# A change to a kernel

A Trainium2 kernel in Tile for eight cores. Each change is traced through the code before it is run; then its result is given, and at the end why.

## The inputs

From the reference program:

~~~python
D_MODEL = 1024
BATCH = 1
SEQ = 256
DEPTH = 2
CHUNK = 64
Q_BLOCK = 128
D_FF = 2816
EPS = 1e-6
MLA_HEADS = 8
MLA_NOPE = 64
MLA_ROPE = 32
MLA_QK = MLA_NOPE + MLA_ROPE
MLA_V = 64
Q_LORA = 256
KV_LORA = 128
ROPE_BASE = 10000.0
RWKV_HEADS = 8
RWKV_HEAD = 64
RWKV_W = RWKV_HEADS * RWKV_HEAD
DECAY_LORA = 64
A_LORA = 64
GATE_LORA = 160
GN_EPS = 64e-5
MLA_W = MLA_HEADS * MLA_V
MIX_W = MLA_W + RWKV_W
MLA_IN = Q_LORA + KV_LORA + MLA_ROPE
RWKV_SIZES = (RWKV_W, DECAY_LORA, RWKV_W, RWKV_W, A_LORA, GATE_LORA)
RWKV_IN = sum(RWKV_SIZES)
N_IN = MLA_IN + RWKV_IN
kernel_name = 'hybrid_mla_rwkv7_macaron_encoder'
f32 = jnp.float32
_drawn_inputs = setup_float32
def setup_float32(seed: int = 0) -> dict:
    key = jax.random.key(0)
    ks = jax.random.split(key, 40)
    cnt = [0]
    L = DEPTH
    def nxt():
        kk = ks[cnt[0]]
        cnt[0] += 1
        return kk
    def nrm(shape, scale):
        return jax.random.normal(nxt(), shape, jnp.float32) * scale
    def gain(shape):
        return 1.0 + nrm(shape, 0.05)
    def unif(shape, lo, hi):
        return jax.random.uniform(nxt(), shape, jnp.float32, lo, hi)
    return {
        'x': nrm((BATCH, SEQ, D_MODEL), 1.0),
        'ffn1_norm': gain((L, D_MODEL)),
        'ffn1_w_gate': nrm((L, D_MODEL, D_FF), D_MODEL ** -0.5),
        'ffn1_w_up': nrm((L, D_MODEL, D_FF), D_MODEL ** -0.5),
        'ffn1_w_down': nrm((L, D_FF, D_MODEL), D_FF ** -0.5),
        'mix_norm': gain((L, D_MODEL)),
        'w_in': nrm((L, D_MODEL, N_IN), D_MODEL ** -0.5),
        'q_lat_norm': gain((L, Q_LORA)),
        'w_q_up': nrm((L, Q_LORA, MLA_HEADS * MLA_QK), Q_LORA ** -0.5),
        'kv_lat_norm': gain((L, KV_LORA)),
        'w_kv_up': nrm((L, KV_LORA, MLA_HEADS * (MLA_NOPE + MLA_V)), KV_LORA ** -0.5),
        'q_norm': gain((L, MLA_QK)),
        'k_norm': gain((L, MLA_QK)),
        'shift_mu': unif((L, RWKV_IN), 0.0, 1.0),
        'w0': unif((L, RWKV_W), -4.0, 0.0),
        'w2': nrm((L, DECAY_LORA, RWKV_W), 0.5 * DECAY_LORA ** -0.5),
        'a0': nrm((L, RWKV_W), 0.1),
        'a2': nrm((L, A_LORA, RWKV_W), A_LORA ** -0.5),
        'g2': nrm((L, GATE_LORA, RWKV_W), GATE_LORA ** -0.5),
        'k_k': 0.85 + nrm((L, RWKV_W), 0.05),
        'k_a': gain((L, RWKV_W)),
        'r_k': nrm((L, RWKV_HEADS, RWKV_HEAD), 0.1),
        'gn_gain': gain((L, RWKV_W)),
        'gn_bias': nrm((L, RWKV_W), 0.02),
        'out_norm_mla': gain((L, MLA_W)),
        'out_norm_rwkv': gain((L, RWKV_W)),
        'w_out': nrm((L, MIX_W, D_MODEL), MIX_W ** -0.5),
        'ffn2_norm': gain((L, D_MODEL)),
        'ffn2_w_gate': nrm((L, D_MODEL, D_FF), D_MODEL ** -0.5),
        'ffn2_w_up': nrm((L, D_MODEL, D_FF), D_MODEL ** -0.5),
        'ffn2_w_down': nrm((L, D_FF, D_MODEL), D_FF ** -0.5),
    }
def setup_float32(seed=0):
    import zlib
    import numpy as np
    out = dict(_drawn_inputs(seed))
    spreads = {}
    factors = {'k_k': 2.86, 'gn_bias': 3.239, 'ffn2_norm': 2.701}
    for name, (base, spread) in spreads.items():
        noise = np.random.default_rng([zlib.crc32(name.encode()), seed]).standard_normal(out[name].shape)
        drawn = base * np.exp(spread * noise) if base else spread * noise
        out[name] = __import__('jax').numpy.asarray(drawn.astype(out[name].dtype))
    for name, factor in factors.items():
        out[name] = (out[name] * factor).astype(out[name].dtype)
    return out
def setup_inputs():
    return {k: jnp.asarray(v).astype(jnp.bfloat16) for k, v in setup_float32(0).items()}
~~~

## The kernel

This version passes the check below. Parts that the changes do not touch are left out, as marked.

~~~python
import math
import ml_dtypes
import numpy as np
import concourse.bass as bass
from concourse import mybir
BF = mybir.dt.bfloat16
F32 = mybir.dt.float32
AF = mybir.ActivationFunctionType
OP = mybir.AluOpType
AX = mybir.AxisListType
ALL = ("core_a", "core_b", "hbm")
GROUPS = [list(range(8))]
L = 2
EPS = 1e-6
GN_EPS = 64e-5
KAPPA = 0.5 * math.exp(-0.5)
CENTER = 128 * KAPPA
LEVELS = (2, 4, 8, 16, 32, 64)
def input_shard_spec():
    last3 = (None, None, ALL)
    last2 = (None, ALL)
    spec = {n: last3 for n in (
        "ffn1_w_gate", "ffn1_w_up", "ffn1_w_down", "ffn2_w_gate", "ffn2_w_up", "ffn2_w_down",
        "w_q_up", "w_kv_up", "w2", "a2", "g2", "w_out")}
    spec.update({n: last2 for n in (
        "mix_norm", "ffn2_norm", "w0", "a0", "k_k", "k_a", "gn_gain", "gn_bias",
        "out_norm_mla", "out_norm_rwkv")})
    spec["r_k"] = (None, ALL, None)
    return spec
class Plan:
    HOP, DMA_IN, DMA_OUT = 0.16, 1.4, 0.8
    def __init__(self, tc):
        self.tc, self.slot = tc, {}
        self.free = {}
        self.wend, self.rend = {}, {}
        self.pipe = 0.0
        self.gap = 0.0
        self.last_load = 0.0
        self.mark, self.filler, self.tensor = None, None, tc.nc.tensor
        self.written = set()
    def queue(self, eng, key):
        plan = self
        class Queue:
            def __getattr__(self, name):
                fn = getattr(eng, name)
                def record(*a, **k):
                    return Op(plan, key, name, lambda: fn(*a, **k), list(a) + list(k.values()), k)
                return record
        return Queue()
    def send(self, cc, sem, dst, src):
        def fn():
            inc = cc.remote_dma_broadcast_einops(dst, src, remote_sem=sem, repeat="R p f -> S p R f")
            cc.wait_inc(sem, inc, acquire=[dst])
        return Op(self, "G", "send", fn, [dst, src], {})
    def key(self, ap):
        return self.slot.get(ap.name, ap.name)
    def begin(self, op):
        t = self.free.get(op.eng, 0.0)
        if any(n in self.slot and n not in self.written for n in op.names):
            return None
        for n in op.reads:
            if n in self.wend:
                e, k = self.wend[n]
                t = max(t, e + (op.near if k == op.eng else self.HOP))
        for n in op.writes:
            if n in self.wend:
                e, k = self.wend[n]
                if k != "dma" or op.kind != "dma_start":
                    t = max(t, e + (0.0 if k == op.eng else self.HOP))
            for k, e in self.rend.get(n, {}).items():
                t = max(t, e + (0.0 if k == op.eng else self.HOP))
        if op.paced:
            t = max(t, self.last_load + op.paced)
        return t
    def issue(self, op, t):
        if op.eng == "T" and op.warm is not None and self.filler is not None:
            t0 = self.free.get("T", 0.0)
            for n in op.writes:
                if n in self.wend:
                    t0 = max(t0, self.wend[n][0] + (0.0 if self.wend[n][1] == "T" else self.HOP))
                for k, e in self.rend.get(n, {}).items():
                    t0 = max(t0, e + (0.0 if k == "T" else self.HOP))
            o = op.warm
            cols = min(o.free_size(), 128)
            c = max(cols * 0.000513, 0.033)
            for _ in range(int((t - 0.1 - t0) * 0.9 / c)):
                self.tensor.matmul(o[:, 0:cols], lhsT=self.filler[:, 0:o.shape[0]], rhs=self.filler[:, 0:cols], start=True, stop=True)
        ins = op.fn()
        self.written.update(op.outs)
        end = t + op.cost
        self.free[op.eng] = end
        if op.kind == "dma_start":
            if op.paced:
                self.last_load = t
                if self.mark is not None:
                    self.tc.add_manual_dep(ins.ins, self.mark, mybir.DependencyInfo(
                        mybir.DependencyClass.Sync, mybir.DependencyReason.DATA), reason="pace")
            s = max(end + self.DMA_IN, self.pipe)
            self.pipe = s + op.move
            end = self.pipe + self.DMA_OUT
        elif op.kind == "send":
            s = max(end + 0.4, self.pipe)
            self.pipe = s + op.move
            end = self.pipe + 0.4
        elif op.eng == "V":
            self.mark = ins.ins.name
        k = op.eng if op.kind not in ("dma_start", "send") else "dma"
        for n in op.reads:
            r = self.rend.setdefault(n, {})
            r[k] = max(r.get(k, 0.0), end)
        for n in op.writes:
            self.wend[n] = (end, k)
        return ins
    def run(self, gens):
        class Thread:
            pass
        threads = []
        def add(gen, parent):
            th = Thread()
            th.gen, th.parent, th.kids, th.head, th.cond = gen, parent, 0, None, None
            th.lazy = parent.lazy if parent is not None else 0.0
            threads.append(th)
            return th
        def advance(th):
            while True:
                try:
                    v = next(th.gen)
                except StopIteration:
                    threads.remove(th)
                    if th.parent is not None:
                        th.parent.kids -= 1
                        if th.parent.kids == 0:
                            advance(th.parent)
                    return
                if isinstance(v, Op):
                    v.paced = self.gap if v.eng == "D" and getattr(th, "paces", False) else 0.0
                    th.head = v
                    return
                if v[0] == "pace":
                    self.gap, th.paces = v[1], True
                elif v[0] == "lazy":
                    th.lazy = v[1]
                elif v[0] == "until":
                    if not v[1]():
                        th.cond = v[1]
                        return
                elif v[0] == "spawn":
                    th.kids = len(v[1])
                    for k in [add(g, th) for g in v[1]]:
                        advance(k)
                    return
        for th in [add(g, None) for g in gens]:
            advance(th)
        while threads:
            for th in list(threads):
                if th.cond is not None and th.cond():
                    th.cond = None
                    advance(th)
            best, bt, bk = None, None, None
            for th in threads:
                if th.head is not None:
                    t = self.begin(th.head)
                    if t is not None and (bk is None or t + th.lazy < bk - 1e-9):
                        best, bt, bk = th, t, t + th.lazy
            assert best is not None, "threads wait for each other"
            op, best.head = best.head, None
            self.issue(op, bt)
            advance(best)
class Op:
    def __init__(self, plan, eng, kind, fn, args, kw):
        self.eng, self.kind, self.fn, self.paced = eng, kind, fn, 0.0
        aps = [a[:] if not hasattr(a, "space") and hasattr(a, "tensor") else a for a in args if hasattr(a, "rearrange")]
        outs = [kw["out"]] if "out" in kw else aps[:1]
        if "accum_out" in kw:
            outs.append(kw["accum_out"])
        ins = [a for a in aps if all(a is not o for o in outs)]
        self.writes = [plan.key(a) for a in outs]
        self.reads = [plan.key(a) for a in ins]
        self.names = [a.name for a in ins]
        self.outs = [a.name for a in outs]
        self.warm = None
        if kind == "matmul" and kw["start"] and len(outs[0].shape) == 2 and outs[0].shape[1] >= 64 and outs[0].dtype == F32:
            self.warm = outs[0]
        self.near = {"V": 0.06, "S": 0.06, "G": 0.08}.get(eng, 0.0)
        self.move = 0.0
        o = outs[0]
        n = o.free_size()
        if kind == "dma_start":
            self.cost = {"D": 0.39, "G": 0.6}.get(eng, 0.1)
            runs = o.ap[-1][1] * (4 if o.dtype == F32 else 2)
            self.move = max(o.nbytes() / 345e3 * (2.0 if runs < 512 else 1.0), 0.0 if runs > 8 else 0.1)
        elif kind == "send":
            self.cost = 0.05
            self.move = o.nbytes() / 360e3
        elif eng == "T":
            f32 = ins[0].dtype == F32
            self.cost = max(n * 0.000513, 0.033) * (3.3 if f32 else 1.0)
        elif eng == "G":
            self.cost = 0.35 + 0.16 * n if OP.pow in args else 0.06 + n * 0.0025
        else:
            n = max([n] + [a.free_size() for a in ins[:1]])
            spaces = [str(a.space) for a in [o] + ins]
            ps = any("PSUM" in s for s in spaces)
            if eng == "S":
                self.cost = (0.06 if ps else 0.1) + n / 1200 + (0.09 if "accum_out" in kw else 0.0)
            else:
                rate = 0.96
                if not ps and all(a.dtype == BF for a in [o] + ins[:1]):
                    if kind in ("tensor_scalar", "tensor_copy"):
                        rate *= 4
                    elif kind == "tensor_tensor":
                        rate *= 2
                self.cost = 0.06 + n / rate / 1000
                if kind == "tensor_tensor_scan":
                    self.cost += n / 960
def _tables():
    i = np.arange(128)
    row, col = i[:, None], i[None, :]
    ident = (row == col).astype(np.float32)
    strict_up = (row < col).astype(np.float32)
    incl_up = (row <= col).astype(np.float32)
    mask4 = np.concatenate([strict_up, incl_up, strict_up, incl_up], axis=1)
    def off(s):
        return ((row // (2 * s) == col // (2 * s)) & ((row // s) % 2 == 1) & ((col // s) % 2 == 0)).astype(np.float32)
    m1 = off(1)
    lev = np.concatenate([off(s).T for s in LEVELS], axis=1)
    bf = np.concatenate([ident, mask4, m1, m1.T, lev], axis=1)
    pos = np.arange(256, dtype=np.float32)
    inv = (np.float32(10000.0) ** (-np.arange(0, 32, 2, dtype=np.float32) / np.float32(32))).astype(np.float32)
    ang = (pos[:, None] * inv[None, :]).astype(np.float32)
    c, s = np.cos(ang), np.sin(ang)
    cs = np.concatenate([c, c, -s, s], axis=1).reshape(2, 128, 64).transpose(1, 0, 2)
    attn = np.zeros((1, 256), np.float32)
    attn[0, :64] = 1.0
    attn[0, 192:] = -1e9
    return bf, np.ascontiguousarray(cs), attn, ident
def kernel(tc, ins, outs):
    nc = tc.nc
    plan = Plan(tc)
    V, S, G, T, D = (plan.queue(e, k) for e, k in (
# ... lines 241 to 243 left out
    NB = bf_np.shape[1]
# ... lines 245 to 251 left out
    with es:
# ... lines 253 to 257 left out
        def sb(shape, dt, name, pool=None, tag=None):
            t = (pool or wk).tile(shape, dt, name=name, tag=tag or name)
            plan.slot[t[:].name] = tag or name
            return t
        def bank(h, i, dt=F32):
            n = f"q{h}{i}"
            t = ps.tile([128, 512 if dt == F32 else 1024], dt, name=n, tag=n)
            plan.slot[t[:].name] = n
            return t
        flags = set()
        tab = sb([128, NB], BF, "tab", cst)
        id32t = sb([128, 128], F32, "id32", cst)
# ... lines 270 to 281 left out
        NP = 40
# ... lines 283 to 293 left out
        def consts():
            yield G.memset(pb[:], 0.0)
            yield G.memset(mhalf[:], -0.5)
            yield V.memset(ones[:], 1.0)
            plan.filler = ones
            yield V.memset(ones32[:], 1.0)
            yield V.memset(twos[:], 2.0)
            yield V.memset(onev[:, 0:1], 1.0 / 256)
            yield V.memset(onev[:, 1:2], 1.0 / 128)
            yield V.memset(cen[:, 0:1], CENTER)
            yield V.memset(cen[:, 1:2], -CENTER)
        lp = "l p -> p l"
        mu = ins["shift_mu"]
        def params():
            def col(c, n, src, p0=0, p1=128, eng=None):
                return (eng or D).dma_start(out=pb[p0:p1, c:c + n], in_=src)
            yield col(GM, 2, ins["mix_norm"].rearrange(lp))
            yield col(MU, 2, mu[:, 512:576].rearrange(lp), 0, 64)
# ... lines 312 to 322 left out
        def params_sync():
            def col(c, n, src, p0=0, p1=128):
                return D.dma_start(out=pb[p0:p1, c:c + n], in_=src)
            yield col(G1, 2, ins["ffn1_norm"][:, bass.ds(pid * 128, 128)].rearrange(lp))
            yield col(MU, 2, mu[:, bass.ds(pid * 64 + 1088, 64)].rearrange(lp), 64, 128)
            yield col(MU + 4, 2, mu[:, bass.ds(pid * 64, 64)].rearrange(lp), 0, 64)
            yield col(MU + 4, 2, mu[:, bass.ds(pid * 64 + 576, 64)].rearrange(lp), 64, 128)
        def derive():
            yield G.tensor_copy(pf[:, 0:NP], pb[:, 0:NP])
            yield G.tensor_scalar(pf[:, W0:W0 + 4], pf[:, W0:W0 + 4], 0.5, None, OP.mult)
            yield G.tensor_scalar(pf[:, KA:KA + 2], pf[:, KA:KA + 2], 0.5, None, OP.mult)
            yield G.tensor_scalar(pf[:, KA1:KA1 + 2], pf[:, KA:KA + 2], -1.0, 1.0, OP.mult, OP.add)
            for l in range(L):
                yield G.tensor_copy(mub[l][:], pb[:, MU:MU + 8].rearrange("p (t l) -> p t l", l=L)[:, :, l:l + 1].to_broadcast([128, 4, 128]))
            yield G.tensor_scalar(rows[:, :, 0:96], rows[:, :, 0:96], 96 ** -0.5, None, OP.mult)
        def load_rows():
            for n, a, w in (("q_norm", 0, 96), ("k_norm", 96, 96), ("gn_gain", 192, 64), ("gn_bias", 256, 64)):
                yield D.dma_start(out=rows[:, :, a:a + w],
                                  in_=ins[n].rearrange("(o l) w -> o l w", o=1).to_broadcast([128, L, w]))
            yield D.dma_start(out=csb[:], in_=t_cs[:, :, :])
            yield D.dma_start(out=atm[:], in_=t_at[:, :])
            yield D.dma_start(out=tab[:, 128:NB], in_=t_bf[:, 128:NB])
        W = {}
# ... lines 346 to 353 left out
        def load_gu(l, f):
            wg, wu, wd, wd2 = W[l, f]
            g = ins[f"ffn{f}_w_gate"][l].rearrange("(k p) c -> p k c", p=128)
            u = ins[f"ffn{f}_w_up"][l].rearrange("(k p) c -> p k c", p=128)
            for a in range(4):
                yield D.dma_start(out=wg[a][:], in_=g[:, 2 * a:2 * a + 2, :])
                yield D.dma_start(out=wu[a][:], in_=u[:, 2 * a:2 * a + 2, :])
        def load_dn(l, f):
            wg, wu, wd, wd2 = W[l, f]
            dn = ins[f"ffn{f}_w_down"][l].rearrange("(r c) d -> r c d", r=8)
            for a in (0, 4):
                yield D.dma_start(out=wd[:, a:a + 4].rearrange("p r e d -> p r (e d)"),
                                  in_=dn[a:a + 4, 0:256, :].rearrange("r (p e) d -> p r (e d)", e=2))
            for a in (0, 4):
                yield D.dma_start(out=wd2[:, a:a + 4], in_=dn[a:a + 4, 256:352, :].rearrange("r p d -> p r d"))
# ... lines 369 to 378 left out
            for a in (0, 2, 4, 6):
                yield D.dma_start(out=win[:, a:a + 2, 512:928], in_=src[:, a:a + 2, 0:416])
            yield D.dma_start(out=lor[0:64, 0:64], in_=ins["w2"][l])
            yield D.dma_start(out=lor[0:64, 64:128], in_=ins["a2"][l])
            yield D.dma_start(out=lor[0:64, 128:192], in_=ins["g2"][l][0:64, :])
            yield D.dma_start(out=lor[0:96, 192:256], in_=ins["g2"][l][64:160, :])
            yield D.dma_start(out=wq[:], in_=ins["w_q_up"][l].rearrange("(t p) c -> p t c", p=128))
            yield D.dma_start(out=wkv[:], in_=ins["w_kv_up"][l])
            for h in range(2):
                yield D.dma_start(out=wo[64 * h:64 * h + 64],
                                  in_=ins["w_out"][l][512 * h:512 * h + 512, :].rearrange("(r p) d -> p r d", p=64))
        xbuf, sbuf_, ybuf, abuf = {}, {}, {}, {}
        shared = []
        for h in range(2):
            for i in range(3):
                xbuf[h, i] = xbuf[h, i + 3] = sb([128, 8, 128], BF, f"xr{h}{i}", rp)
                sbuf_[h, i] = sbuf_[h, i + 3] = sb([128, 8, 1], F32, f"sr{h}{i}", rp)
                shared += [xbuf[h, i][:], sbuf_[h, i][:]]
            xbuf[h, 6] = xbuf[h, 0]
            ybuf[h, 0] = ybuf[h, 1] = sb([128, 8, 66], F32, f"yr{h}", rp)
            shared.append(ybuf[h, 0][:])
            for j in range(3):
                abuf[h, j] = sb([128 if j < 2 else 96, 8, 128], BF, f"ar{h}{j}", rp)
                shared.append(abuf[h, j][:])
        NSEM = 2 * (11 + L + 3 * 2 * L)
        cc = es.enter_context(tc.collective(replica_groups=GROUPS, shared_outs=shared, sems=NSEM))
        sems = iter(cc.sems)
        def gather(dst, src):
            yield plan.send(cc, next(sems), dst, src)
        def bfv(ap):
            return ap.bitcast(BF)
        ss0 = [sb([128, 1], F32, f"ss0{h}", cst) for h in range(2)]
        x32 = [sb([128, 128], F32, f"x32{h}", tag=f"cum{h}") for h in range(2)]
        xT = [sb([128, 128], F32, f"xT{h}", cst) for h in range(2)]
        xt_tok = [sb([128, 128], F32, f"xtok{h}", cst) for h in range(2)]
        state = {}
        def par(*gens):
            yield ("spawn", gens)
        def until(d, k):
            yield ("until", lambda: k in d)
        def send_x(h, i, gcol):
            xs = sb([128, 128], BF, f"xs{h}")
            yield V.tensor_scalar(xs[:], xT[h][:], pf[:, gcol:gcol + 1], None, OP.mult)
            sq = sb([128, 128], BF, f"xsq{h}")
            yield S.activation(sq[:], xT[h][:], AF.Square)
            yield from gather(xbuf[h, i][:], xs[:])
            m = bank(h, 3)
            yield T.matmul(m[:, 0:1], lhsT=sq[:], rhs=ones[:, 0:1], start=True, stop=True)
            ss = sb([128, 1], F32, f"ss{h}")
            yield V.tensor_scalar(ss[:], m[:, 0:1], 1.0 / 1024, EPS / 8, OP.mult, OP.add)
            yield from gather(sbuf_[h, i][:], ss[:])
        def rstd_of(h, i, res, tl=None):
            red = sb([128, 1], F32, f"red{h}")
            if i == 0:
                yield V.tensor_scalar(red[:], ss0[h][:], 1.0 / 1024, EPS, OP.mult, OP.add)
            else:
                yield V.reduce_sum(red[:], sbuf_[h, i][:].rearrange("p r o -> p (r o)"), axis=AX.X)
            r = sb([128, 1], F32, f"rstd{h}")
            yield G.tensor_tensor(r[:], red[:], mhalf[:, 0:1], OP.pow)
            m = bank(h, 3)
            yield T.matmul(m[:, 0:128], lhsT=r[:].to_broadcast([128, 128]), rhs=id32, start=True, stop=True)
            rbc = sb([128, 128], F32, f"rbc{h}")
            yield S.copy(rbc[:], m[:, 0:128])
            res += [r, rbc]
            if tl is not None:
                tl["res"] = res
        def ffn(l, f, h, xi, final):
            wg, wu, wd, wd2 = W[l, f]
            xb = xbuf[h, xi] if xi else xb0[h]
            res, tl = [], {}
            pj = {}
            def gate():
                for j in range(3):
                    M = 128 if j < 2 else 96
                    p = bank(h, j)
                    for n, w in ((0, wg), (1, wu)):
                        for k in range(8):
                            if j < 2:
                                lhs = w[k // 2][:, k % 2, 0:256].rearrange("p (m e) -> p e m", e=2)[:, j, :]
                            else:
                                lhs = w[k // 2][:, k % 2, 256:352]
                            yield T.matmul(p[0:M, 128 * n:128 * n + 128], lhsT=lhs, rhs=xb[:, k, :], start=k == 0, stop=k == 7)
                    pj[j] = p
            def acts():
                yield from until(tl, "res")
                for j in range(3):
                    yield from until(pj, j)
                    yield from act(j, pj[j])
            def act(j, p):
                M = 128 if j < 2 else 96
                gu = sb([128, 2, 128], BF, f"gu{h}", tag=(f"LM{h}", f"pr2{h}")[j % 2])
                yield V.tensor_tensor(gu[0:M], p[0:M, 0:256].rearrange("p (a t) -> p a t", a=2),
                                res[1][0:M].unsqueeze(1).to_broadcast([M, 2, 128]), OP.mult)
                th = sb([128, 128], BF, f"th{h}", tag=f"th{h}{j % 2}")
                yield S.activation(th[0:M], gu[0:M, 0, :], AF.Tanh, scale=0.5)
                t2 = sb([128, 128], BF, f"t2{h}", tag=f"t2{h}{j % 2}")
                yield V.scalar_tensor_tensor(t2[0:M], th[0:M], 1.0, gu[0:M, 0, :], OP.add, OP.mult)
                snd = sb([M, 128], BF, f"as{h}{j}", tag=f"as{h}{j}")
                yield V.tensor_tensor(snd[:], t2[0:M], gu[0:M, 1, :], OP.mult)
                yield from gather(abuf[h, j][:], snd[:])
            yield from par(rstd_of(h, xi, res, tl), gate(), acts())
            yield from until(flags, ("d", l, f))
            p = bank(h, 3)
            for j in range(3):
                a = abuf[h, j]
                for rk in range(8):
                    w = wd[:, rk, j, :] if j < 2 else wd2[:, rk, :]
                    lhs, rhs = (a[:, rk, :], w) if final else (w, a[:, rk, :])
                    yield T.matmul(p[:, 0:128], lhsT=lhs, rhs=rhs, start=(j == 0 and rk == 0), stop=(j == 2 and rk == 7))
            if final:
                o = sb([128, 128], BF, f"os{h}")
                yield V.scalar_tensor_tensor(o[:], p[:, 0:128], 0.25, xt_tok[h][:], OP.mult, OP.add)
                yield from gather(xbuf[h, 6][:], o[:])
                yield D.dma_start(out=out[0, 128 * h:128 * h + 128, :].rearrange("t (r d) -> t r d", r=8), in_=xbuf[h, 6][:])
            else:
                yield V.scalar_tensor_tensor(xT[h][:], p[:, 0:128], 0.25, xT[h][:], OP.mult, OP.add)
        def mix(l, h, xi):
            win, lor, wq, wkv, wo = W[l, "m"]
            xb = xbuf[h, xi]
            res = []
            tl = {}
            def proj(p, c, c0, M=128):
                for k in range(8):
                    yield T.matmul(p[0:M, c:c + 128], lhsT=win[:, k, c0:c0 + M], rhs=xb[:, k, :], start=k == 0, stop=k == 7)
            def proj_ab():
                pA = bank(h, 0)
                yield from proj(pA, 0, 0)
                yield from proj(pA, 128, 288)
                tl["pA"] = pA
                pB = bank(h, 1)
                yield from proj(pB, 0, 128)
                yield from proj(pB, 128, 416)
                tl["pB"] = pB
                yield from proj_c()
            def proj_c():
                pC = bank(h, 2)
                yield from proj(pC, 0, 512)
                yield from proj(pC, 128, 640)
                yield from proj(pC, 256, 768)
                for k in range(8):
                    yield T.matmul(pC[:, 384:416], lhsT=xb[:, k, :], rhs=win[:, k, 896:928], start=k == 0, stop=k == 7)
                tl["pC"] = pC
            ym = sb([128, 128], BF, f"ym{h}")
            ysn = sb([128, 66], F32, f"ysn{h}")
            def rwkv():
                yield from until(tl, "res")
                sx, rbc = tl["res"]
                rbc2 = rbc[:].unsqueeze(1).to_broadcast([128, 2, 128])
                P = sb([128, 4, 129], BF, f"P{h}{l}", cst)
                if h == 0:
                    yield G.memset(P[:, :, 0:1], 0.0)
                else:
                    yield from until(state, ("P", l))
                    yield G.tensor_copy(P[:, :, 0:1], state["P", l][:, :, 128:129])
                dd = sb([128, 4, 128], BF, f"dd{h}")
                def raw(g, p):
                    yield V.tensor_tensor(P[:, g:g + 2, 1:129], p[:, 0:256].rearrange("p (a t) -> p a t", a=2), rbc2, OP.mult)
                    yield V.tensor_tensor(dd[:, g:g + 2, :], P[:, g:g + 2, 0:128], P[:, g:g + 2, 1:129], OP.subtract)
# ... lines 537 to 541 left out
                kT = sb([64, 128], BF, f"kT{h}")
                yield from until(tl, "pA")
                yield from raw(0, tl["pA"])
                yield V.tensor_tensor(dd[:, 0:2, :], dd[:, 0:2, :], mub[l][:, 0:2, :], OP.mult)
                yield V.tensor_tensor(s_wa[:], dd[0:64, 0:2, :], P[0:64, 0:2, 1:129], OP.add)
                tw = sb([64, 128], BF, f"tw{h}")
                yield S.activation(tw[:], s_w, AF.Tanh)
                yield from until(tl, "pB")
                yield from raw(2, tl["pB"])
                state["P", l] = P
                yield V.tensor_tensor(dd[:, 2, :], dd[:, 2, :], mub[l][:, 2, :], OP.mult)
                yield V.tensor_tensor(kT[:], dd[64:128, 2, :], P[64:128, 2, 1:129], OP.add)
                kx = sb([64, 128], BF, f"kx{h}")
                kx2 = sb([64, 128], BF, f"kx2{h}")
                yield S.activation(kx2[:], kT[:], AF.Square, scale=pf[0:64, KK + l:KK + l + 1])
                yield V.tensor_scalar(kx[:], kT[:], pf[0:64, KK + l:KK + l + 1], None, OP.mult)
                yield V.tensor_tensor(rT[:], dd[0:64, 2, :], P[0:64, 2, 1:129], OP.add)
                mz = bank(h, 3)
                yield T.matmul(mz[0:64, 128:256], lhsT=lor[0:64, 64:128], rhs=s_a, start=True, stop=True)
# ... lines 561 to 566 left out
                yield G.memset(cum[:, 0:1], 0.0)
                yield V.tensor_tensor_scan(cum[:, 1:129], ones32[0:64, :], thw[:], 0.0, OP.add, OP.add)
                mk = bank(h, 0)
                yield T.matmul(mk[:, 0:1], lhsT=kx2[:], rhs=twos[:, 0:1], start=True, stop=True)
                kn = sb([128, 1], F32, f"kn{h}")
                yield V.tensor_scalar(kn[:], mk[:, 0:1], 2e-24, -1.0, OP.max, OP.mult)
                yield V.reciprocal(kn[:], kn[:])
                mk2 = bank(h, 0)
                yield T.matmul(mk2[0:64, 0:128], lhsT=kn[:].to_broadcast([128, 64]), rhs=id32, start=True, stop=True)
                E = sb([64, 129], BF, f"E{h}")
# ... lines 577 to 581 left out
                bb = sb([64, 128], BF, f"bb{h}")
                yield V.scalar_tensor_tensor(bb[:], tha[:], 1.0, kx[:], OP.add, OP.mult)
                kf = sb([64, 128], BF, f"kf{h}")
                yield S.activation(kf[:], tha[:], AF.Identity, bias=pf[0:64, KA1 + l:KA1 + l + 1], scale=pf[0:64, KA + l:KA + l + 1])
                kp = sb([64, 128], BF, f"kp{h}")
                yield V.tensor_tensor(kp[:], kT[:], kf[:], OP.mult)
                AR = sb([64, 2, 128], BF, f"AR{h}")
                BK = sb([64, 2, 128], BF, f"BK{h}")
# ... lines 590 to 599 left out
                LM = sb([128, 512], BF, f"LM{h}")
                TM = sb([128, 128], BF, f"TM{h}0")
                TT = sb([128, 128], BF, f"TT{h}0")
                LT = sb([128, 6, 128], BF, f"LT{h}")
                def level_mask(e, n):
                    m = n if n < 2 else 5
                    yield e.tensor_tensor(LT[:, n:m + 1], LM[:, 0:128].unsqueeze(1).to_broadcast([128, m + 1 - n, 128]),
                                          lev[:, 128 * n:128 * m + 128].rearrange("p (a t) -> p a t", t=128), OP.mult)
                    for i in range(n, m + 1):
                        tl["lev", i] = 1
                LR = sb([128, 384], BF, f"LR{h}")
                def back():
                    yield from level_mask(V, 1)
                    yield G.tensor_tensor(s_vg[:], dd[64:128, 0:2, :], P[64:128, 0:2, 1:129], OP.add)
                    tl["vg"] = 1
                    yield from level_mask(V, 2)
                    yield V.tensor_tensor(LM[:, 128:512], LR[:], mask4[:, 128:512], OP.mult)
                    tl["LM"] = 1
                    yield G.tensor_tensor(dd[0:96, 3, :], dd[0:96, 3, :], mub[l][0:96, 3, :], OP.mult)
                    yield G.tensor_tensor(s_g1[:], dd[0:96, 3, :], P[0:96, 3, 1:129], OP.add)
                    tl["g1"] = 1
                def vt():
                    yield from until(tl, "vg")
                    mt = bank(h, 3, BF)
                    yield T.transpose(mt[:, 0:64], s_v, ident[0:64, 0:64])
# ... lines 625 to 640 left out
                for n in range(6):
                    if n > 0:
                        yield from until(tl, ("lev", n))
                    mx = bank(h, 0)
                    yield T.matmul(mx[:, 0:128], lhsT=LT[:, n, :], rhs=TM[:], start=True, stop=n > 0)
                    if n == 0:
                        yield T.matmul(mx[:, 0:128], lhsT=LT[:, n, :], rhs=ident, start=False, stop=True)
                    X = sb([128, 128], BF, f"X{h}")
# ... lines 649 to 662 left out
                    if n < 5:
                        yield V.tensor_copy(M2[:], my[:, 0:128])
                        TM = M2
                    T2 = sb([128, 128], BF, f"TT{h}{(n + 1) % 2}")
                    yield S.copy(T2[:], my[:, 128:256])
                    TT = T2
                yield from until(tl, "LM")
                yield from until(tl, "vbk")
                vbk = tl["vbk"]
                Vt = vbk[:, 0:64]
                mr = bank(h, 0)
                if h == 1:
                    yield from until(state, ("S", l))
                yield T.matmul(mr[:, 0:64], lhsT=LM[:, 256:384], rhs=Vt, start=True, stop=h == 0)
                if h == 1:
                    S0 = state["S", l]
                    yield T.matmul(mr[:, 0:64], lhsT=AR[:, 0, :], rhs=S0[:], start=False, stop=True)
                RH = sb([128, 64], BF, f"RH{h}")
# ... lines 681 to 683 left out
                U = sb([128, 64], BF, f"U{h}")
# ... lines 685 to 694 left out
                ve = sb([128, 1], F32, f"ve{h}")
                yield V.tensor_scalar(ve[:], mv[:, 1:2], GN_EPS, None, OP.add)
                rg = sb([128, 1], F32, f"rg{h}")
                yield G.tensor_tensor(rg[:], ve[:], mhalf[:, 0:1], OP.pow)
                yield from until(tl, "gg")
                yn = sb([128, 64], F32, f"yn{h}")
                yield V.scalar_tensor_tensor(yn[:], mY[:, 0:64], mv[:, 0:1], tl["gg"][:], OP.subtract, OP.mult)
                if h == 0:
# ... lines 703 to 709 left out
                    state["S", l] = S0
                yield V.scalar_tensor_tensor(ym[:, 64:128], yn[:], rg[:], tl["gb"][:], OP.mult, OP.add)
                jk = sb([128, 64], F32, f"jk{h}")
                yield S.activation(jk[:], ym[:, 64:128], AF.Square, accum_out=ysn[:, 65:66])
            def pool_side():
                yield ("lazy", 0.8)
                yield from until(tl, "L0")
                yield from tl["L0"]()
            def vt_side():
                yield ("lazy", 0.5)
                yield from until(tl, "vt")
                yield from tl["vt"]()
            def gate_bonus():
                yield ("lazy", 1.0)
                yield from until(tl, "gin")
                rT, kp, Vt, s_g0, s_g1 = tl["gin"]
                yield from until(tl, "g1")
                rkp = sb([64, 128], BF, f"rkp{h}")
                yield G.tensor_scalar(rkp[:], kp[:], pf[0:64, RK + l:RK + l + 1], None, OP.mult)
# ... lines 729 to 731 left out
                yield S.activation(tg[0:96, 1, :], s_g1[0:96], AF.Tanh, scale=0.5)
                yield from until(flags, ("lor", l))
                mg = bank(h, 3)
                yield T.matmul(mg[:, 0:64], lhsT=ones[0:64, :], rhs=lor[0:64, 128:192], start=True, stop=False)
# ... lines 736 to 741 left out
                vb = sb([128, 64], F32, f"vb{h}")
                yield V.scalar_tensor_tensor(vb[:], Vt, bon[:], rows[:, l, 256:320], OP.mult, OP.add)
                gg = sb([128, 64], F32, f"gg{h}")
                gb = sb([128, 64], F32, f"gb{h}")
# ... lines 746 to 748 left out
            def mla():
                yield ("lazy", 0.5)
                yield from until(tl, "pC")
                yield from until(tl, "res")
                sx, rbc = tl["res"]
                pC = tl["pC"]
# ... lines 755 to 771 left out
                sg = sb([128, 2], F32, f"sg{h}")
                yield V.tensor_scalar(sg[:], mq[:, 224:226], sx2[:], EPS, OP.mult, OP.add)
                sgp = sb([128, 2], F32, f"sgp{h}")
                yield G.tensor_tensor(sgp[:], sg[:], mhalf[:, 0:2], OP.pow)
# ... lines 776 to 785 left out
                for i in range(2):
                    yield S.activation(qk2[:, i, :], qk[:, i, :], AF.Square, accum_out=sr[:, i:i + 1])
                yield V.tensor_scalar(sr[:], sr[:], 1.0 / 96, EPS, OP.mult, OP.add)
                rr = sb([128, 2], F32, f"rr{h}")
                yield G.tensor_tensor(rr[:], sr[:], mhalf[:, 0:2], OP.pow)
# ... lines 791 to 794 left out
                yield G.tensor_tensor(qg[:, :, 64:96], qg[:, :, 64:96], cos, OP.mult)
                yield G.tensor_tensor(qg[:, :, 64:96], qg[:, :, 64:96], rot[:], OP.add)
                qf = sb([128, 2, 96], BF, f"qf{h}")
                for i in range(2):
# ... lines 799 to 801 left out
                yield T.transpose(mqt[0:96, 128:256], qf[:, 1, :], ident)
                qkT = sb([96, 2, 128], BF, f"qkT{h}{l}", cst)
                yield S.copy(qkT[:], mqt[0:96, 0:256].rearrange("p (a t) -> p a t", a=2))
                state["a", l, h] = (qkT, Vm)
                K = 128 * (h + 1)
                if h == 1:
                    yield from until(state, ("a", l, 0))
                msc = bank(h, 2)
                for b in range(h + 1):
                    kT_b = state["a", l, b][0]
                    yield T.matmul(msc[:, 128 * b:128 * b + 128], lhsT=qkT[:, 0, :], rhs=kT_b[:, 1, :], start=True, stop=b < h)
                yield T.matmul(msc[:, 128 * h:128 * h + 128], lhsT=atm[:, 0:128], rhs=atm[:, 128:256], start=False, stop=True)
                nm = sb([128, 1], F32, f"nm{h}")
                yield V.reduce_max(nm[:], msc[:, 0:K], axis=AX.X, negate=True)
                pr = sb([128, 256], BF, f"pr{h}")
                sm = sb([128, 1], F32, f"sm{h}")
                yield S.activation(pr[:, 0:K], msc[:, 0:K], AF.Exp, bias=nm[:], accum_out=sm[:])
                mpt = bank(h, 2, BF)
                for b in range(h + 1):
                    yield T.transpose(mpt[:, 128 * b:128 * b + 128], pr[:, 128 * b:128 * b + 128], ident)
                pT = sb([128, 256], BF, f"pT{h}")
                yield S.copy(pT[:, 0:K], mpt[:, 0:K])
                rs = sb([128, 1], F32, f"rs{h}")
                yield V.reciprocal(rs[:], sm[:])
                mo = bank(h, 2)
                for b in range(h + 1):
                    yield T.matmul(mo[:, 0:64], lhsT=pT[:, 128 * b:128 * b + 128], rhs=state["a", l, b][1][:], start=b == 0, stop=b == h)
                yield V.tensor_scalar(ym[:, 0:64], mo[:, 0:64], rs[:], None, OP.mult)
                jk2 = sb([128, 64], F32, f"jk2{h}")
                yield S.activation(jk2[:], ym[:, 0:64], AF.Square, accum_out=ysn[:, 64:65])
            yield from par(rstd_of(h, xi, res, tl), proj_ab(), rwkv(), pool_side(), vt_side(), mla(), gate_bonus())
            myt = bank(h, 2, BF)
            yield T.transpose(myt[:, 0:128], ym[:], ident)
            yield V.tensor_scalar(bfv(ysn[:, 0:64]), myt[:, 0:128], pf[:, GO + l:GO + l + 1], None, OP.mult)
            yr = ybuf[h, l]
            yield from gather(yr[:], ysn[:])
            po = (bank(h, 0), bank(h, 1))
            for half in range(2):
                q0 = 64 * half
                for r in range(8):
                    yield T.matmul(po[half][:, 0:128], lhsT=wo[q0:q0 + 64, r, :],
                             rhs=yr[q0:q0 + 64, r, 0:64].bitcast(BF), start=r == 0, stop=r == 7)
            yred = sb([128, 2], F32, f"yred{h}")
            yield V.reduce_sum(yred[:], yr[:, :, 64:66].rearrange("p r c -> p c r"), axis=AX.X)
            yield V.tensor_scalar(yred[:], yred[:], 1.0 / 512, EPS, OP.mult, OP.add)
            yrs = sb([128, 2], F32, f"yrs{h}")
            yield G.tensor_tensor(yrs[:], yred[:], mhalf[:, 0:2], OP.pow)
            mbc = bank(h, 3)
            for i in range(2):
                yield T.matmul(mbc[:, 128 * i:128 * i + 128], lhsT=yrs[:, i:i + 1].to_broadcast([128, 128]), rhs=id32, start=True, stop=True)
            bc2 = sb([128, 256], F32, f"bc2{h}", tag=f"LT{h}")
            yield S.copy(bc2[:], mbc[:, 0:256])
            pr2 = sb([128, 256], F32, f"pr2{h}")
            yield V.tensor_tensor(pr2[:, 0:128], po[0][:, 0:128], bc2[:, 0:128], OP.mult)
            yield V.tensor_tensor(xT[h][:], xT[h][:], pr2[:, 0:128], OP.add)
            yield V.tensor_tensor(pr2[:, 128:256], po[1][:, 0:128], bc2[:, 128:256], OP.mult)
            yield V.tensor_tensor(xT[h][:], xT[h][:], pr2[:, 128:256], OP.add)
        def start(h):
            yield V.tensor_copy(x32[h][:], x_my[:, h, :])
            m = bank(h, 3)
            yield T.transpose(m[:, 0:128], x32[h][:], id32)
            yield V.tensor_copy(xT[h][:], m[:, 0:128])
        def first(h):
            sqj = sb([128, 1024], BF, "sqj", tag="LT0")
            yield S.activation(sqj[:], x_in[:, h, :], AF.Square, accum_out=ss0[h][:])
            mb = bank(h, 2, BF)
            for k in range(8):
                yield T.transpose(mb[:, 128 * k:128 * k + 128], x_in[:, h, 128 * k:128 * k + 128], ident)
            mb3 = mb[:].rearrange("p (k t) -> p k t", k=8)
            for a in (0, 4):
                yield V.tensor_tensor(xb0[h][:, a:a + 4, :], mb3[:, a:a + 4, :],
                                      g1b[:, a:a + 4].unsqueeze(2).to_broadcast([128, 4, 128]), OP.mult)
        def mark(k, g):
            yield from g
            flags.add(k)
        def lead():
            yield D.dma_start(out=x_in[:, 0, :], in_=ins["x"][0][0:128, :])
            yield D.dma_start(out=tab[:, 0:128], in_=t_bf[:, 0:128])
            yield D.dma_start(out=g1b[:], in_=ins["ffn1_norm"][0].rearrange("(k p) -> p k", p=128))
            g = load_gu(0, 1)
            for _ in range(4):
                yield next(g)
            yield D.dma_start(out=x_in[:, 1, :], in_=ins["x"][0][128:256, :])
            yield from g
            yield D.dma_start(out=id32, in_=t_id[:, :])
            yield D.dma_start(out=x_my[:], in_=ins["x"][0][:, bass.ds(pid * 128, 128)].rearrange("(h p) d -> p h d", p=128))
            yield from mark(("d", 0, 1), load_dn(0, 1))
            yield from params()
            yield from mark("ps", params_sync())
            yield from mark(("m", 0), load_mix(0))
            yield from mark("rows", load_rows())
            yield ("pace", 1.7)
            yield from load_gu(0, 2)
            yield from mark(("d", 0, 2), load_dn(0, 2))
            yield from load_gu(1, 1)
            yield from mark(("d", 1, 1), load_dn(1, 1))
            yield from mark(("m", 1), load_mix(1))
            yield from load_gu(1, 2)
            yield from mark(("d", 1, 2), load_dn(1, 2))
        def stream(h):
            yield from par(first(h), start(h), ffn(0, 1, h, 0, False))
            for l in range(L):
                if l:
                    yield from ffn(l, 1, h, 3 * l, False)
                yield from until(flags, "params")
                yield from send_x(h, 3 * l + 1, GM + l)
                yield from until(flags, ("m", l))
                yield from mix(l, h, 3 * l + 1)
                yield from send_x(h, 3 * l + 2, G2 + l)
                if l == L - 1:
                    m = bank(h, 3)
                    yield T.transpose(m[:, 0:128], xT[h][:], id32)
                    yield S.copy(xt_tok[h][:], m[:, 0:128])
                yield from ffn(l, 2, h, 3 * l + 2, l == L - 1)
                if l < L - 1:
                    yield from send_x(h, 3 * l + 3, G1 + l + 1)
        def params_all():
            yield ("lazy", 1.0)
            yield from until(flags, "ps")
            yield from until(flags, "rows")
            yield from mark("params", derive())
            for l in range(L):
                yield from until(flags, ("m", l))
                lor = W[l, "m"][1]
                yield G.tensor_scalar(lor[0:64, 128:192], lor[0:64, 128:192], 0.5, None, OP.mult)
                yield G.tensor_scalar(lor[0:96, 192:256], lor[0:96, 192:256], 0.5, None, OP.mult)
                flags.add(("lor", l))
        with tc.manual_schedule():
            plan.run([consts(), lead(), params_all(), stream(0), stream(1)])
~~~

## The check

Each version is built for the chip and then run in the instruction-level simulator with its race detector on. The run must end, and the outputs must be finite and agree with the reference within bounds. A version can fail by a data race, a semaphore race, a deadlock, NaN or inf, wrong values, a read of memory that it has not written, or a refusal by the build. The simulator fills memory that was never written with NaN and refuses most reads of bytes that still belong to an earlier tile. Tile gives a tile its slot at its first write; tiles of one tag take their slots in the order in which the code first writes them, while other ready work may be reordered; a deadlock over slots is found when the kernel is built.

## Change 1, to the kernel above

~~~diff
--- before.py
+++ after.py
@@ -55,7 +55,7 @@
     def key(self, ap):
         return self.slot.get(ap.name, ap.name)
     def begin(self, op):
-        t = self.free.get(op.eng, 0.0)
+        t = 0.0
         if any(n in self.slot and n not in self.written for n in op.names):
             return None
         for n in op.reads:
@@ -71,7 +71,7 @@
                 t = max(t, e + (0.0 if k == op.eng else self.HOP))
         if op.paced:
             t = max(t, self.last_load + op.paced)
-        return t
+        return t, max(t, self.free.get(op.eng, 0.0))
     def issue(self, op, t):
         if op.eng == "T" and op.warm is not None and self.filler is not None:
             t0 = self.free.get("T", 0.0)
@@ -160,8 +160,11 @@
             for th in threads:
                 if th.head is not None:
                     t = self.begin(th.head)
-                    if t is not None and (bk is None or t + th.lazy < bk - 1e-9):
-                        best, bt, bk = th, t, t + th.lazy
+                    if t is None:
+                        continue
+                    k = (max(t[1], t[0] + th.lazy), t[0] + th.lazy)
+                    if bk is None or k < bk:
+                        best, bt, bk = th, t[1], k
             assert best is not None, "threads wait for each other"
             op, best.head = best.head, None
             self.issue(op, bt)
~~~

### Trace

1. Hunks in order. (a) `begin` starts from `t = 0.0` in place of `self.free`. (b) `begin` returns `t, max(t, self.free...)`, a pair (ready, start). (c) `run` skips `None` and picks the smallest `k = (max(start, ready + lazy), ready + lazy)`, passing `t[1]` to `issue`. No tile, bank, tag, semaphore or shape changes; what can move is the emission order under `tc.manual_schedule()`, and with it the number of fillers and the targets of the pace dependency.

2. Types and call sites. Does anything still use the scalar? `begin` is called only in `run`; `None` goes to `continue` before indexing; `bt = t[1]` is a float, so `self.issue(op, bt)` is unchanged in kind. `start` equals the old value: a max of the same terms, with `free` joined last. Pacing is still inside. Closed.

3. What order results? With lazy 0, the earliest start wins as before; a tie goes to the earlier ready time, not the earlier thread. With lazy 0.5, ready 10 and free 12, the old key was 12.5; the new one is (12, 10.5). A lazy op is no longer pushed behind a newcomer with ready 12. On a busy engine the order is nearly first ready, first served.

4. Can an op be emitted before its producer? Each thread holds one head, and code after a `yield` runs after `issue`, so `tl`, `flags` and `state` are set after emission. `n in self.slot and n not in self.written` blocks reads of a never-written name. It does not see partial writes, so those need tracing.

5. Partial write: `first` writes `xb0[h]` in halves a=0 and a=4, while `gate` reads `xb[:, k, :]` once the name is written. Could k=4 be emitted before the second half? Let the first half end at e on V. The second half has ready e and start V.free. Matmul k=0 has ready e+0.16; k=4 cannot start before about e+0.16+4*0.066 = e+0.42. Only V work of over 0.16 with an earlier ready time could intrude: past e+0.16 matmul k=0 is emitted first, and its read, kept in `rend`, then holds the second half back behind k=1 and so on to k=4. The `red` op of `rstd_of` may, at 0.061. The gu products need all 16 matmuls of j=0 plus `res`, hence `id32`, loaded after the whole of `load_gu`; `x32` needs `x_my`, later still. `x_in[:, 1]` is loaded before half of the gate weights. By the printed costs the second half goes first in both streams.

6. `pb`: could `G.memset(pb[:], 0.0)` fall after a `params` load? Its key is (0, 0) and `consts` is the first thread; the strict `k < bk` keeps it first. The `derive` ops stay behind flags "ps" and "rows", and `send_x` behind "params".

7. One bank, two threads. Bank (h,3) serves, among others, `rstd_of`, `start`, mz, `vt` and `gate_bonus`. A later tile's first write emitted before an earlier tile's read makes T wait; a cycle needs the earlier tile, its read, or an op ahead of that read on its engine still to depend on that write or on T work behind it. Its consumers precede `vt` in the sequential `rwkv` thread, as far as printed lines show.

8. `vt` against `gate_bonus`: suppose mt ends at m. Its read has second key m+0.16+0.5; mg cannot have a key below m+1. If the reading engine is busy, mg may be emitted first, but an op that follows mg has its second key above m+1, so the read wins that engine's tie and no cycle forms. The old key would have let such a newcomer pass. `gate_bonus` also waits for `gin`, which carries `Vt`. Lines of `vt` and `gate_bonus` are left out, so the exact point where `gin` is set stays open.

9. `start` and `rstd_of` in the opening `par`: `id32` precedes `x_my` on D, so the rstd matmul is ready first and its S copy soon after. The transpose would wait for that copy; S work ahead of it is Square on DMA data, so no cycle. mb on bank 2 is read by V before xb0 is complete, and gate j=2 comes after 32 matmuls on xb0.

10. Remote buffers: can a send overwrite a peer's unread data? Reusing `xbuf[h, 1]` as index 4 follows several gathers that need every peer's projections; `abuf` and `ybuf` reuse follows `xT` and `send_x` likewise. Order is data-driven. `next(sems)` is drawn in one plan, identical on all cores; the count is unchanged.

11. Fillers: the count uses the same start formula and writes `op.warm`, which the following `start=True` matmul overwrites; each bank's accumulation groups run in sequence within a thread. The pace dependency points to an already emitted V instruction.

12. Weighing: no certain fault. The riskiest access is the bank (h,3) handover between `vt` and `gate_bonus`, closed by the ready-ordered tie in `k` and by `until(tl, "gin")`; a slot deadlock is the residual risk. The forecast is a pass.

Verdict before the run: it passes the check (chance of passing: 75 in 100).

### Result

The version read memory that it had not written, or went out of bounds.

~~~text
concourse.bass_interp.WorkerFailure: Worker process crashed during simulation: 1 (exit code 1), 2 (exit code 1), 3 (exit code 1), 4 (exit code 1), 5 (exit code 1), 7 (exit code 1), 8 (exit code 1)
Worker 1 raised RuntimeError: Attempt to read data for sbuf tensor xb00_129 (id: 24) accessed memory that's uninitialized
(The other workers' errors are in this exception's `raised`, and on stderr.)
~~~

## Trying a fix

Worker 1 reads `xb00_129`, likely `xb0[0]`; the suffix and id 24 only identify the tile. Step 5 missed the other stream. `wend` is per tile, so both streams' transposes become ready together after the second `x_in` load. The new tie by ready time alternates them. Stream 1's first V half is then ready before e, where stream 0's first half ends, and beats stream 0's second half, ready at e. It holds V for 0.06 + 512/960 = 0.593. The k=4 matmul starts at e + 0.16 + 4 * 0.066 = e + 0.42, because one half already marks the name in `written`; it is emitted first and reads columns never written. The changed `k` in `run` set this off. A repair can make `gate` wait for both halves. A flag per stream does so, covers `xb0[1]` too, and keeps the new key. Other printed cross-thread partial writes have flags or joins, except `x_in`, whose second load is issued at 2.73, before 3.51.

~~~diff
--- before.py
+++ after.py
@@ -452,4 +452,6 @@
             pj = {}
             def gate():
+                if xi == 0:
+                    yield from until(state, ("x", h))
                 for j in range(3):
                     M = 128 if j < 2 else 96
@@ -875,4 +877,5 @@
                 yield V.tensor_tensor(xb0[h][:, a:a + 4, :], mb3[:, a:a + 4, :],
                                       g1b[:, a:a + 4].unsqueeze(2).to_broadcast([128, 4, 128]), OP.mult)
+            state["x", h] = 1
         def mark(k, g):
             yield from g
~~~

`state["x", h]` is set only after the second half has been issued, so every gate matmul follows both writes of its `xb0[h]`. `first` never waits for `gate`, so the flag adds no cycle, and no tile or semaphore is added. It also puts gate j=2 behind both reads of `mb`. The remaining risk is a fault that the crash hid, such as a bank (h,3) handover or a partial write in left-out lines; a pass remains more likely. Chance of passing: 76 in 100.

The patched version passed the check.

The run confirms that ordering `gate` after both halves cures the fault; it was not run on a chip. It also puts the matmuls k=0 to 3, which need only the first half, behind the second; a wait before k=4 would order as much as the fault needs. The first cause's "alternates them" is false: stream 0's eight transposes are emitted first. Its "except `x_in`" also misses `onev` and `cen`, each written by two memsets without a flag. The tile's name rests on a left-out line.

## Why change 1 failed

The transposes do not alternate. Each `first` thread yields its Square before its transposes, and both Squares queue on S, stream 1's starting 0.1+1024/1200+0.09 = 1.043 after stream 0's. So all eight of stream 0's transposes, and its first V half, are emitted before it. Stream 1's eight are then planned on T directly behind and finish 8 × 0.0657 = 0.525 later.

Stream 1's first half is therefore ready about 0.07 before e. Stream 0's `red`, ready slightly earlier still, takes V for 0.061 first. The earlier ready times win both ties, and V is taken until about e+0.65, past k=4 at e+0.42.

The old scalar key tied at e, and the earlier thread, stream 0, kept its second half next.

A chip would be harmed as well: by the code's emission order the matmul precedes the only write of its bytes, so it consumes stale data (not run).

The trace in hindsight. Step 5 went wrong. It put the right question, then closed with "By the printed costs the second half goes first in both streams." Its list of V work held `red`, the gu products and `x32`, but not the other stream's first half. It noted that "`x_in[:, 1]` is loaded before half of the gate weights" but did not follow that load into stream 1's work on V.

The second `x_in` load is the eighth D operation, planned at 7 × 0.39 = 2.73. The first load ends at about 0.39+1.4+0.76+0.8 = 3.35, so the second is emitted before any reader, and `self.wend[n] = (end, k)` holds back the reads of both streams alike. The lag of 0.525 between the streams' transposes is less than the 0.593 of a V half.

Step 3 had already stated the tie rule that decides the case; it was not applied to the two `first` threads. Step 12's "no certain fault" and its choice of bank (h,3) as the riskiest access inherit the error. Step 9's "the rstd matmul is ready first" looks only at the order of the loads: by the printed costs it holds for stream 0, but stream 1's later Square and the queue on V make its `start` transpose ready first. That slip has no part in this failure.

To carry over. When a scheduler's tie-break changes and its written-guard goes by tile name, check each tile written in several parts: price every other thread's operation that can now come between the parts against the first reader of the tile.
